# A change to a kernel

A Trainium2 kernel in Tile. Each change is traced through the code before it is run; then its result is given, and at the end why.

## The inputs

From the reference program:

~~~python
D_MODEL = 1024
BATCH = 1
SEQ = 512
DEPTH = 1
HEAD_DIM = 64
POOL_WINDOWS = (2, 4, 8, 16)
POOL_WIDTH = D_MODEL // 4
POOL_GROUP = POOL_WIDTH // len(POOL_WINDOWS)
RWKV_WIDTH = 3 * D_MODEL // 8
RWKV_HEADS = RWKV_WIDTH // HEAD_DIM
DECAY_LORA = 64
ICLR_LORA = 64
GATE_LORA = 128
VRES_LORA = 32
RWKV_GN_EPS = 64e-5
RWKV_COLS = 3 * RWKV_WIDTH + DECAY_LORA + ICLR_LORA + GATE_LORA
MLSTM_WIDTH = D_MODEL - POOL_WIDTH - RWKV_WIDTH
MLSTM_HEADS = MLSTM_WIDTH // HEAD_DIM
MLSTM_CONV = 4
MLSTM_CHUNK = 64
MLSTM_COLS = 4 * MLSTM_WIDTH + 2 * MLSTM_HEADS
D_MIX = POOL_WIDTH + RWKV_WIDTH + MLSTM_WIDTH
D_IN = POOL_WIDTH + RWKV_COLS + MLSTM_COLS
N_EXPERTS = 32
TOP_K = 4
D_FF = D_MODEL
SWIGLU_LIMIT = 7.0
SWIGLU_ALPHA = 1.702
MOE_BLOCK = 256
LN_EPS = 1e-5
DEEPNORM_ALPHA = (2 * DEPTH) ** 0.25
DEEPNORM_BETA = (8 * DEPTH) ** -0.25
kernel_name = 'hybrid_pool_rwkv7_mlstm_moe_deepnorm'
F32 = jnp.float32
~~~

The reference program's inputs, by name, type and shape:

~~~text
x: float32 [1, 512, 1024]
w_in: float32 [1, 1024, 3212]
pool_w: float32 [1, 4, 64, 64]
pool_scale: float32 [1, 256]
rwkv_mu: float32 [1, 1408]
rwkv_w0: float32 [1, 384]
rwkv_w2: float32 [1, 64, 384]
rwkv_a0: float32 [1, 384]
rwkv_a2: float32 [1, 64, 384]
rwkv_g2: float32 [1, 128, 384]
rwkv_kk_scale: float32 [1, 384]
rwkv_ka: float32 [1, 384]
rwkv_rk: float32 [1, 6, 64]
rwkv_lnx_g: float32 [1, 384]
rwkv_lnx_b: float32 [1, 384]
rwkv_v0: float32 [0, 384]
rwkv_v1: float32 [0, 1024, 32]
rwkv_v2: float32 [0, 32, 384]
mlstm_conv_w: float32 [1, 4, 768]
mlstm_conv_b: float32 [1, 768]
mlstm_b_i: float32 [1, 6]
mlstm_b_f: float32 [1, 6]
mlstm_norm_g: float32 [1, 384]
w_out: float32 [1, 1024, 1024]
ln1_g: float32 [1, 1024]
ln1_b: float32 [1, 1024]
router_w: float32 [1, 1024, 32]
router_b: float32 [1, 32]
w_gate_up: float32 [1, 32, 1024, 2048]
b_gate_up: float32 [1, 32, 2048]
w_down: float32 [1, 32, 1024, 1024]
b_down: float32 [1, 32, 1024]
ln2_g: float32 [1, 1024]
ln2_b: float32 [1, 1024]
~~~

## The kernel

This version passes the check below. Parts that the changes do not touch are left out, as marked.

~~~python
import math
from contextlib import ExitStack
import numpy as np
import concourse.bass as bass
import concourse.tile as tile
from concourse import mybir
import concourse._compat as _compat
def _warn_once_fixed(msg, *args, **kwargs):
    kwargs.pop("level", None)
_compat.warn_once_per_call_stack = _warn_once_fixed
_compat.log.warn_once_per_call_stack = _warn_once_fixed
try:
    bass.log.warn_once_per_call_stack = _warn_once_fixed
# ... lines 14 to 18 left out
I32 = mybir.dt.int32
U32 = mybir.dt.uint32
AF = mybir.ActivationFunctionType
OP = mybir.AluOpType
AX = mybir.AxisListType
PSUM = bass.MemoryType.PSUM
DRAM = bass.MemoryType.DRAM
T, D, NT, NK = 512, 1024, 4, 8
NE, FF = 32, 1024
KAPPA = math.exp(-0.5)
ALPHA = 2.0 ** 0.25
CAP = 96
OB = 104
PADROWS = 128
CONST_W = {}
def _consts():
    P = np.arange(128)
    cols = {}
    cols["ident"] = np.eye(128)
    strict = (P[:, None] < P[None, :]).astype(np.float64)
    incl = (P[:, None] <= P[None, :]).astype(np.float64)
    cols["mask2"] = np.concatenate([strict, incl], 1)
    cols["mneg"] = np.where(incl > 0, 0.0, -30000.0)
    cols["bd1"] = (P[:, None] // 64 == P[None, :] // 64).astype(np.float64)
    sel = np.zeros((128, 3, 128))
# ... lines 44 to 46 left out
    cols["sel"] = sel.reshape(128, 384)
    rc = np.zeros((128, 2, 16))
    rp = np.zeros((128, 2))
    for j in range(2):
        for h in range(2):
            w = (2, 4, 8, 16)[2 * j + h]
            rc[64 * h:64 * h + 64, j, :] = 1.0 / np.minimum(np.arange(16) + 1, w)
            rp[64 * h:64 * h + 64, j] = 1.0 / w
# ... lines 55 to 61 stand in the diff
    cols["bd2"] = (P[:, None] // 64 == np.arange(2)[None]).astype(np.float64)
    at, parts = {}, []
    n = 0
    for k, a in cols.items():
        at[k] = (n, a.shape[1])
        n += a.shape[1]
        parts.append(a)
    return np.concatenate(parts, 1).astype(np.float32), at
# ... lines 70 to 78 left out
WC = 520
class Trunk:
    def __init__(self, ctx, tc, a):
        self.ctx, self.tc, self.nc, self.a = ctx, tc, tc.nc, a
    def setup(self):
        nc, tc, a = self.nc, self.tc, self.a
        self.cp = cp = self.ctx.enter_context(tc.tile_pool(name="const", bufs=1))
        self.dp = self.ctx.enter_context(tc.tile_pool(name="dram", bufs=1, space=DRAM))
        self.ident = cp.tile([128, 128], F32, name="ident")
        nc.scalar.dma_start(self.ident, a["consts"][:, 0:128])
        self.C = cp.tile([128, CONSTS.shape[1] - 128], F32, name="cst")
        nc.scalar.dma_start(self.C, a["consts"][:, 128:])
        self.c = {k: self.C[:, o - 128:o - 128 + n] for k, (o, n) in CAT.items() if k != "ident"}
        self.wd = self.dp.tile([6, T], F32, name="wd")
        self.tab = self.dp.tile([NE * 512, 2], F32, name="tab")
        self.hd = self.dp.tile([T + PADROWS, D], F32, name="hd")
        self.yd = self.dp.tile([T + PADROWS, D], F32, name="yd")
    def params(self):
        nc, a, cp = self.nc, self.a, self.sp
        prow = cp.tile([NPR, 128], F32, name="prow")
        for key, src in (("mu", a["rwkv_mu"]), ("w0", a["rwkv_w0"]), ("a0", a["rwkv_a0"]),
# ... lines 100 to 102 left out
            s = bass.AP(tensor=src.tensor, offset=src.offset, ap=[[128, n], [1, 128]])
            nc.scalar.dma_start(prow[PAT[key]:PAT[key] + n], s)
        p = self.bank()
        nc.tensor.transpose(p[:, :NPR], prow, self.ident[:NPR, :NPR])
        self.pc = cp.tile([128, NPR], F32, name="pcol")
        nc.vector.tensor_copy(self.pc, p[:, :NPR])
        self.omm = cp.tile([128, 11], F32, name="omm")
        nc.vector.tensor_scalar(self.omm, self.col("mu", 0, 11), -1.0, 1.0, OP.mult, OP.add)
        self.half = cp.tile([128, 9], F32, name="half")
        for i, key in enumerate(("w0", "a0", "ka")):
            nc.vector.tensor_scalar(self.half[:, 3 * i:3 * i + 3], self.col(key, 0, 3), 0.5, None, OP.mult)
    def slot(self, tag, name, dt=F32):
        n, bufs = SLOTS[tag]
        return (self.vp if tag == "v" else self.gp).tile([128, n], dt, name=name, tag=tag, bufs=bufs)
    def col(self, key, j, n=1):
        return self.pc[:, PAT[key] + j:PAT[key] + j + n]
    def bank(self, tag="ps"):
        return self.ps.tile([128, 512], F32, name=tag, tag=tag, bufs=4 if tag == "ps" else 2)
    def split(self, src, hi, lo, eng=None):
        nc = self.nc
        nc.scalar.activation(hi, src, AF.Copy)
        return (eng or nc.vector).tensor_tensor(lo, src, hi, OP.subtract)
    def wtiles(self, k, n):
        return [self.wp.tile([128, WC], dt, name=nm, tag=nm, bufs=self.wbufs[nm])[:, :k * n].rearrange("p (k c) -> p k c", k=k)
                for nm, dt in (("wraw", F32), ("whi", F32R), ("wlo", F32R))]
    def bcast(self, t, src, n):
        return self.nc.scalar.dma_start(t, bass.AP(tensor=src.tensor, offset=src.offset, ap=[[0, 128], [1, n]]))
    def load_x(self):
        nc = self.nc
        self.xhi = [self.slot("x", f"xhi{q}", F32R)[:, :2048].rearrange("p (k t) -> p k t", k=4) for q in range(2)]
        self.xlo = [self.slot("x", f"xlo{q}", F32R)[:, :2048].rearrange("p (k t) -> p k t", k=4) for q in range(2)]
        xs = [None] * NT
        for half in range(2):
            c = slice(512 * half, 512 * half + 512)
            for i in range(NT):
                if half == 0 and i % 2 == 0:
                    x = self.slot("t", f"xraw{i}")
# ... lines 140 to 142 left out
        for k in range(NK):
            p = self.bank()
            for i in range(NT):
                nc.tensor.transpose(p[:, i * 128:(i + 1) * 128], xs[i][:, k * 128:(k + 1) * 128], self.ident)
            self.split(p, self.xhi[k // 4][:, k % 4], self.xlo[k // 4][:, k % 4])
    def load_w(self, c0, n, m, eng=None):
        src = self.a["w_in"].rearrange("(k p) c -> p k c", p=128)
        out = []
        for q in range(0, NK, m):
            raw, hi, lo = self.wtiles(m, n)
            self.nc.sync.dma_start(raw, src[:, q:q + m, c0:c0 + n])
            self.split(raw, hi, lo, eng)
# ... lines 155 to 167 left out
    def ml_vo(self):
        nc = self.nc
        s = self.sV1 = self.slot("t", "V1")
        self.V1 = s[:, :1560].rearrange("p (i h v) -> p i h v", i=NT, h=6)
        nc.gpsimd.memset(self.V1[:, :, :, 64:65], 1.0)
        s = self.slot("t", "so")
# ... lines 174 to 176 left out
        for q in range(3):
            w = self.load_w(2432 + 256 * q, 256, 2, nc.gpsimd)
            ps = [self.bank("pi" if i < 2 else "pm") for i in range(NT)]
            for k in range(NK):
                hi, lo = w[k]
                for i in range(NT):
                    t = slice(i * 128, i * 128 + 128)
# ... lines 184 to 187 left out
            for i in range(NT):
                p, V = ps[i], self.V1[:, i]
                v4 = lambda x: x.rearrange("p (h v) -> p h v", v=64)
                if q == 0:
                    nc.scalar.activation(V[:, 0:4, 0:64], v4(p[:, :256]), AF.Copy)
                elif q == 1:
                    nc.scalar.activation(V[:, 4:6, 0:64], v4(p[:, 0:128]), AF.Copy)
# ... lines 195 to 200 left out
    def ml_qk(self, js):
        nc = self.nc
        if 0 in js:
            self.cv = self.slot("v", "cv")
            qs, ks = self.sqk = self.slot("v", "qs"), self.slot("v", "ks")
            self.q2 = [qs[:, j * 512:j * 512 + 512] for j in range(3)]
            self.k2 = [ks[:, j * 512:j * 512 + 512] for j in range(3)]
        for j in js:
            p = self.inproj_T(1664 + 128 * j)
            x, th = (self.cv[:, (j % 2) * 1024 + 512 * z:(j % 2) * 1024 + 512 * z + 512] for z in range(2))
            nc.scalar.activation(x, p, AF.Identity, bias=self.col("cb", j), scale=self.col("cw", 18 + j))
            for s in range(1, 4):
                nc.vector.scalar_tensor_tensor(x[:, s:], p[:, :T - s], self.col("cw", 6 * (3 - s) + j), x[:, s:], OP.mult, OP.add)
            nc.scalar.activation(th, x, AF.Tanh, scale=0.5)
            nc.vector.scalar_tensor_tensor((self.q2 if j < 3 else self.k2)[j % 3], th, 1.0, x, OP.add, OP.mult)
    def ml_gates(self):
        nc = self.nc
        raw, hi, lo = self.wtiles(NK, 38)
        src = self.a["w_in"].rearrange("(k p) c -> p k c", p=128)
        bias = self.sp.tile([38, 1], F32, name="gbias")
        nc.gpsimd.memset(raw, 0.0)
        for o, c0, b in ((0, 3200, "mlstm_b_i"), (32, 3206, "mlstm_b_f")):
            nc.sync.dma_start(raw[:, :, o:o + 6], src[:, :, c0:c0 + 6])
            b = self.a[b]
            nc.scalar.dma_start(bias[o:o + 6], bass.AP(tensor=b.tensor, offset=b.offset, ap=[[1, 6], [1, 1]]))
# ... lines 226 to 244 left out
        nc.scalar.activation(ab, ab, AF.Exp, scale=-1.0)
        nc.scalar.activation(ab, ab, AF.Ln, bias=1.0)
# ... lines 247 to 283 left out
        nc.sync.dma_start(DW, bass.AP(tensor=self.wd.tensor, offset=self.wd.offset + i * 128, ap=[[0, 128], [T, 6], [1, 128]]))
# ... lines 285 to 364 left out
    def head_norm(self, src, dst, eps):
        nc, sm = self.nc, self.sp
        st = sm.tile([128, 6, 6], F32, name="bst", bufs=2)
# ... lines 368 to 377 left out
    def pool(self):
# ... lines 379 to 386 left out
        for j in range(2):
# ... lines 388 to 392 left out
            for step in range(2 + 2 * j):
                rows = slice(64, 128) if step == 1 + 2 * j else slice(0, 128)
# ... lines 395 to 412 left out
        nc.scalar.activation(dst, p, AF.Copy, scale=self.omm[:, j:j + 1])
# ... lines 414 to 437 left out
        self.rt = [sv[:, 1536:2048], sb[:, 1536:2048]]
# ... lines 439 to 456 left out
    def rwkv_prep(self, j):
# ... lines 458 to 464 left out
        kt, at, bt, u = s1[:, 0:512], s1[:, 1548:2060], nr, kk
# ... lines 466 to 476 left out
        nc.scalar.activation(E, cs, AF.Exp, scale=-KAPPA)
        nc.scalar.activation(Ei, cs, AF.Exp, scale=KAPPA)
# ... lines 479 to 499 left out
        rt = self.rt[j]
# ... lines 501 to 530 left out
    def rwkv_scores(self, j):
        nc, c = self.nc, self.c
        at, bt, kt, cj = self.pj[j]
        rt = self.rt[j]
        for i in range(NT):
            ti = slice(i * 128, i * 128 + 128)
            tm = self.sp.tile([128, 2, 2, 128], F32, name="mkv", tag="mkv", bufs=2)
            mab, mrb, yrk, _ = self.M[i]
            for hh in range(2):
                hd = 2 * j + hh
                rows = slice(64 * hh, 64 * hh + 64)
# ... lines 542 to 550 left out
            for hh in range(2):
                hd = 2 * j + hh
# ... lines 553 to 557 left out
    def rwkv_base(self):
        nc = self.nc
        sa, sb = self.slot("t", "ba"), self.slot("t", "bb")
# ... lines 561 to 566 left out
        for i in range(NT):
            for q in range(4):
                b = slice(32 * q, 32 * q + 32)
                src, dst = self.M[i][0][b, :, b], v24(dc)[b, 6 * i:6 * i + 6]
                nc.scalar.activation(dst, src, AF.Copy)
# ... lines 572 to 577 left out
        for t in range(31):
            v = pr[:, :(t + 1) * (31 - t)].rearrange("p (j s) -> p j s", j=t + 1)
            nc.vector.tensor_tensor(v, xb[:, 0:t + 1, t].unsqueeze(2).to_broadcast([96, t + 1, 31 - t]),
                                    mb[:, t, t + 1:].unsqueeze(1).to_broadcast([96, t + 1, 31 - t]), OP.mult)
# ... lines 582 to 587 left out
    def after(self, ins, what, how=mybir.DependencyClass.NoSync):
        self.tc.add_manual_dep(ins.ins, what.ins.name, mybir.DependencyInfo(how, mybir.DependencyReason.DATA),
                               reason="storage")
    def rwkv_base_out(self):
        nc = self.nc
        xtc, xc = self.base_out
        self.XT, self.X = [], []
        sx = self.slot("x", "X")
# ... lines 596 to 598 left out
        for q2 in range(2):
            s1 = self.slot("x", "XT")
            self.after(nc.gpsimd.memset(s1[:, :1536], 0.0), self.m_ins)
            for ii in range(2):
                i = 2 * q2 + ii
                XT = s1[:, ii * 768:ii * 768 + 768].rearrange("p (h t) -> p h t", h=6)
                X = sx[:, i * 384:i * 384 + 384].rearrange("p (h t) -> p h t", h=6)
                for q in range(4):
                    b = slice(32 * q, 32 * q + 32)
                    nc.scalar.activation(XT[b, :, b], xtc[b, 6 * i:6 * i + 6], AF.Copy)
                    if q < 2:
                        nc.vector.tensor_copy(X[b, :, b], xc[b, 6 * i:6 * i + 6])
                self.XT.append(XT)
                self.X.append(X)
        self.yb = sx
        p = self.bank()
        for i in range(NT):
            nc.tensor.transpose(p[:, i * 128:i * 128 + 128], self.bonT[:, i * 128:i * 128 + 128], self.ident)
        nc.scalar.activation(self.bon, p.rearrange("p (i j h) -> p i j h", i=NT, j=4)[:, :, 0:3, 0:2], AF.Copy)
    def rwkv_inv(self, i):
        nc = self.nc
        X, XT, M, R = self.X[i], self.XT[i], self.M[i][0], self.R[i]
# ... lines 621 to 626 left out
        for b in (0, 64):
            lo, hi = slice(b, b + 32), slice(b + 32, b + 64)
# ... lines 629 to 636 left out
            if b == 0:
# ... lines 638 to 640 left out
                nc.scalar.activation(X[hi, :, 0:32], p2[hi, :192].rearrange("p (h s) -> p h s", h=6), AF.Copy)
            nc.vector.tensor_copy(XT[lo, :, hi], p[lo, :192].rearrange("p (h s) -> p h s", h=6))
        lo, hi = slice(0, 64), slice(64, 128)
        p = self.bank()
        for h in range(6):
            nc.tensor.matmul(p[hi, h * 64:h * 64 + 64], M[lo, h, hi], X[lo, h], start=True, stop=True)
# ... lines 647 to 654 left out
        for g in range(2):
# ... lines 656 to 658 left out
            else:
                nc.scalar.activation(W[:, :, 3 * g:3 * g + 3], src, AF.Copy)
        p = self.bank()
        for j in range(3):
            nc.tensor.transpose(p[:, j * 128:j * 128 + 128], W[:, 0, 2 * j:2 * j + 2], self.ident)
        self.inv_ins = nc.vector.tensor_copy(AT, p[:, :384].rearrange("p (j t) -> p j t", j=3))
        return W, AT, U, R.rearrange("p h c -> p (h c)")
    def rwkv_chain(self, i, st, w):
# ... lines 667 to 671 left out
        else:
            p = self.bank()
            for j in range(3):
                nc.tensor.matmul(p[:, j * 128:j * 128 + 128], AT[:, j], st[:, j], start=True, stop=True)
            nc.vector.tensor_tensor(U, p[:, :384].rearrange("p (h v) -> p h v", h=6), W[:, 1], OP.add)
        sn = None
        if i < NT - 1:
            sn = self.Sb[i % 2]
            if i:
                for hh in range(2):
                    r = slice(64 * hh, 64 * hh + 64)
                    nc.vector.tensor_tensor(self.SF[r], self.H[r, :, i], st[r, :, r], OP.add)
# ... lines 684 to 686 left out
            for hh in range(2):
                r = slice(64 * hh, 64 * hh + 64)
                src = self.SF[r] if i else self.H[r, :, 0]
                nc.vector.tensor_tensor(self.SF[r], p[r, :384].rearrange("p (j v) -> p j v", j=3)[:, :, r], src, OP.add)
                nc.vector.tensor_tensor(sn[r, :, r], self.SF[r], self.Fs[r, :, i].unsqueeze(2).to_broadcast([64, 3, 64]), OP.mult)
        py = self.bank()
        for j in range(3):
            if i:
                nc.tensor.matmul(py[:, j * 128:j * 128 + 128], self.rt[j][:, i * 128:i * 128 + 128], st[:, j], start=True, stop=False)
# ... lines 696 to 700 left out
    def rwkv_post(self, i, w):
# ... lines 702 to 707 left out
        nc.scalar.activation(g, p[:, :384], AF.Copy)
        bon = self.bon[:, i].rearrange("p j h -> p (j h)")
        nc.gpsimd.tensor_tensor(v6(b), v6(self.Vt[:, i]), bon.unsqueeze(2).to_broadcast([128, 6, 64]), OP.mult)
# ... lines 711 to 715 left out
        nc.vector.tensor_tensor(yf, yf, b, OP.add)
        return yf
    def prod3(self, o, x, w, first, last):
        nc = self.nc
        nc.tensor.matmul(o, x[0], w[0], start=first, stop=False)
        nc.tensor.matmul(o, x[0], w[1], start=False, stop=False)
        nc.tensor.matmul(o, x[1], w[0], start=False, stop=last)
# ... lines 723 to 728 stand in the diff
            for t in ([slice(i * 128, i * 128 + 128) for i in range(NT)] if k == 0 else [slice(0, 512)]):
                src = self.M[t.start // 128][3] if k == 0 else self.yp if k == 1 else self.mm[:, k - 5]
                self.after(nc.scalar.activation(hi[:, t], src, AF.Copy), self.ml_ins)
                nc.gpsimd.tensor_tensor(lo[:, t], src, hi[:, t], OP.subtract)
            mix[k] = (hi, lo)
        self.res = []
        for q in range(2):
            s = self.slot("x", f"res{q}")
            for j in range(2):
# ... lines 738 to 741 left out
                self.res.append(r)
        for half in range(2):
            c0 = 512 * half
            ps = [self.bank("pi" if i < 2 else "pm") for i in range(NT)]
            for k in (0, 1, 5, 6, 7):
                raw, hi, lo = self.wtiles(1, 512)
                nc.sync.dma_start(raw[:, 0], self.a["w_out"][k * 128:k * 128 + 128, c0:c0 + 512])
                self.split(raw, hi, lo, nc.gpsimd)
                for i in range(NT):
                    t = slice(i * 128, i * 128 + 128)
                    self.prod3(ps[i], [z[:, t] for z in mix[k]], [hi[:, 0], lo[:, 0]], k == 0, k == 7)
            for i in range(NT):
                r = self.res[i][:, c0:c0 + 512]
                self.gate_ins = nc.vector.scalar_tensor_tensor(r, r, ALPHA, ps[i], OP.mult, OP.add)
    def out_second_weights(self):
        nc = self.nc
        s = [self.slot("x" if q < 2 else "t", f"wo{q}", F32R) for q in range(3)]
        self.wo = [[(s[q][:, 512 * z:512 * z + 512], s[q][:, 1024 + 512 * z:1536 + 512 * z]) for z in range(2)] for q in range(3)]
        for z in range(2):
            for q, k in enumerate((2, 3, 4)):
                raw = self.wp.tile([128, WC], F32, name="wraw", tag="wraw", bufs=self.wbufs["wraw"])[:, :512]
                nc.sync.dma_start(raw, self.a["w_out"][k * 128:k * 128 + 128, 512 * z:512 * z + 512])
                hi, lo = self.wo[q][z]
                self.after(nc.scalar.activation(hi, raw, AF.Copy), self.gate_ins)
                nc.gpsimd.tensor_tensor(lo, raw, hi, OP.subtract)
        s = self.slot("t", "ln1")
        self.lng, self.lnb = s[:, 0:1024], s[:, 1024:2048]
        for t, n in ((self.lng, "ln1_g"), (self.lnb, "ln1_b")):
            src = self.a[n]
            d = nc.scalar.dma_start(t, bass.AP(tensor=src.tensor, offset=src.offset, ap=[[0, 128], [1, D]]))
# ... lines 772 to 780 stand in the diff
        nc = self.nc
        st = sm.tile([128, 2, 6], F32, name="lst", bufs=2)
        mv = sm.tile([128, 8], F32, name="lmv", bufs=2)
        for q in range(2):
            nc.vector.bn_stats(st[:, q], r[:, 512 * q:512 * q + 512])
        nc.vector.bn_aggr(mv[:, 0:2], st)
        nc.vector.tensor_scalar(mv[:, 2:3], mv[:, 1:2], 1e-5, None, OP.add)
        self.rsqrt(mv[:, 3:4], mv[:, 2:3], mv[:, 4:5])
        nc.vector.scalar_tensor_tensor(mv[:, 5:6], mv[:, 0:1], -1.0, mv[:, 3:4], OP.mult, OP.mult)
        for q in range(2):
            c = slice(512 * q, 512 * q + 512)
            nc.scalar.activation(r[:, c], r[:, c], AF.Identity, bias=mv[:, 5:6], scale=mv[:, 3:4])
            nc.vector.tensor_tensor(r[:, c], r[:, c], g[:, c], OP.mult)
            (nc.gpsimd if q else nc.vector).tensor_tensor(r[:, c], r[:, c], b[:, c], OP.add)
# ... lines 795 to 801 stand in the diff
        t = slice(i * 128, i * 128 + 128)
        r = self.res[i]
        for half in range(2):
            cs = slice(512 * half, 512 * half + 512)
            p = self.bank("pi")
            for q in range(3):
                self.prod3(p, [z[:, q] for z in mr], self.wo[q][half], q == 0, q == 2)
            nc.vector.tensor_tensor(r[:, cs], p, r[:, cs], OP.add)
        self.layer_norm(sp, r, self.lng, self.lnb)
# ... lines 811 to 821 stand in the diff
                nc.tensor.transpose(p[:, k * 128:k * 128 + 128], r[:, (4 * q + k) * 128:(4 * q + k) * 128 + 128], self.ident)
            nc.scalar.activation(hT[:, 4 * q:4 * q + 4], p.rearrange("p (k t) -> p k t", k=4), AF.Copy)
        p = self.bank()
# ... lines 825 to 881 stand in the diff
        nc.gpsimd.memset(self.onesb, 1.0)
        self.trib = sp.tile([128, 128], BF, name="trib")
        nc.vector.tensor_copy(self.trib, c["mask2"][:, 0:128])
        m = sp.tile([128, NT, NE], F32, name="mk")
# ... lines 886 to 929 stand in the diff
        self.nchunk = 0
        self.mw = ctx.enter_context(tc.tile_pool(name="moe", bufs=1, reuse_waits="tile"))
        self.ring = ctx.enter_context(tc.tile_pool(name="ring", bufs=1, reuse_waits="tile"))
        self.mps = ctx.enter_context(tc.tile_pool(name="mps", bufs=1, space=PSUM))
    def moe_biases(self):
        nc, mw, b = self.nc, self.mw, self.a["b_gate_up"]
        raw = mw.tile([128, 2304], F32, name="glu")
        src = lambda q, w: bass.AP(tensor=b.tensor, offset=b.offset + 1024 * q, ap=[[2048, NE], [w, 1024 // w], [1, w]])
        for q in range(2):
            for s in range(2):
                nc.scalar.dma_start(raw[64 * s:64 * s + 64, 512 * q:512 * q + 512], src(q, 512))
            nc.scalar.dma_start(raw[:, 1024 + 256 * q:1280 + 256 * q], src(q, 256))
        hi = mw.tile([128, 1536], F32R, name="bhi")
        lo = mw.tile([128, 512], F32R, name="blo")
        nc.scalar.activation(hi, raw[:, 0:1536], AF.Copy)
        nc.vector.tensor_tensor(hi[64:128, 0:1024], raw[64:128, 0:1024], hi[64:128, 0:1024], OP.subtract)
        nc.vector.tensor_tensor(lo, raw[:, 1024:1536], hi[:, 1024:1536], OP.subtract)
        self.b0 = [hi[:, 0:512], hi[:, 512:1024]]
        self.b2 = [hi[:, 1024:1536], lo]
    def chunk(self):
# ... lines 950 to 954 left out
        else:
            w = self.slot(tag, "wc")[:, 0:2048]
        return w, (self.m_ins if tag == "r" else self.ring_ins) if self.nchunk <= 18 else None
    def load(self, dst, src, gate):
        i = self.nc.sync.dma_start(dst, src)
        if gate is not None:
            self.after(i, gate)
    def load_gu(self, e):
        out = []
        for k in range(NK):
            w, gate = self.chunk()
            self.load(w, self.a["w_gate_up"][e, k * 128:(k + 1) * 128], gate)
            out.append(w)
        return out
    def load_dn(self, e):
        out = []
        for k in range(0, NK, 2):
            w, gate = self.chunk()
            self.load(w.rearrange("p (k c) -> p k c", k=2), self.a["w_down"][e, k * 128:(k + 2) * 128].rearrange("(k p) c -> p k c", p=128), gate)
            out += [w[:, 0:1024], w[:, 1024:2048]]
        return out
    def expert_gather(self, e):
        x = self.mw.tile([128, D], F32, name="xg", bufs=2)
        self.nc.gpsimd.indirect_dma_start(out=x[0:CAP], out_offset=None, in_=self.hd,
                                          in_offset=bass.IndirectOffsetOnAxis(ap=self.gidx[:, e:e + 1], axis=0))
# ... lines 980 to 982 left out
    def expert_xT(self, e, x):
        nc = self.nc
        xT = self.mw.tile([128, NK, CAP], F32, name="xT", bufs=2)
        for q in range(2):
            p = self.tbank()
            for k in range(4):
                nc.tensor.transpose(p[:, k * CAP:k * CAP + CAP], x[0:CAP, (4 * q + k) * 128:(4 * q + k) * 128 + 128], self.ident[0:CAP, 0:CAP])
            nc.scalar.activation(xT[:, 4 * q:4 * q + 4], p[:, :4 * CAP].rearrange("p (k t) -> p k t", k=4), AF.Copy)
        sel = self.mw.tile([128, 2, 128], F32R, name="sel", bufs=2)
        nc.vector.tensor_scalar(sel[:, 0], self.c["bsel0"], 2.0 * e, None, OP.is_equal)
        nc.vector.tensor_scalar(sel[:, 1], self.c["bsel2"], 4.0 * e, None, OP.is_equal)
# ... lines 994 to 1013 left out
    def swiglu(self, p):
# ... lines 1015 to 1017 left out
        for o, n, g, l in ((0, 512, p[0], p[1]), (512, 256, p[2][:, 0:256], p[2][:, 256:512])):
            c = slice(o, o + n)
# ... lines 1020 to 1025 left out
    def swiglu_T(self, t):
        nc = self.nc
        aT = self.mw.tile([128, 6, 128], F32, name="aT", bufs=2)
        for z0, n in ((0, 4), (4, 2)):
            p = self.tbank()
            for z in range(n):
                nc.tensor.transpose(p[:, z * 128:z * 128 + 128], t[:, (z0 + z) * 128:(z0 + z) * 128 + 128], self.ident)
            nc.scalar.activation(aT[:, z0:z0 + n], p[:, 0:128 * n].rearrange("p (z t) -> p z t", z=n), AF.Copy)
        return aT
    def dn(self, e, aT, wd):
# ... lines 1036 to 1048 left out
        for g, p in enumerate((p0, p2)):
            n = 512 >> g
            o = self.mw.tile([128, n], F32, name=f"eo{g}")
            nc.scalar.activation(o, p, AF.Copy, scale=self.gate[:, g, e:e + 1])
            sts.append(nc.gpsimd.indirect_dma_start(out=self.yd.rearrange("t (c f) -> (t c) f", f=n),
                                                    out_offset=bass.IndirectOffsetOnAxis(ap=self.sidx[:, g, e:e + 1], axis=0),
                                                    in_=o, in_offset=None, compute_op=OP.add))
        self.tc.declare_no_dep(sts[1].ins, sts[0].ins, reason="rows of other slots")
# ... lines 1057 to 1059 left out
    def experts(self):
# ... lines 1061 to 1065 left out
        for e in range(NE):
# ... lines 1067 to 1069 left out
            for k in range(NK):
                self.gu_mm(p, k, t, w[k])
                if k == 3:
                    if e + 1 < NE:
# ... lines 1074 to 1076 left out
                    if e + 2 < NE:
# ... lines 1078 to 1083 left out
    def overflow(self):
        nc, tc = self.nc, self.tc
        most = nc.values_load(self.mxi[0:1, 0:1], min_val=0, max_val=T)
        with tc.If(most > CAP):
            with ExitStack() as ctx:
                pool = ctx.enter_context(tc.tile_pool(name="ov", bufs=1))
                wp = ctx.enter_context(tc.tile_pool(name="ovw", bufs=4))
# ... lines 1091 to 1101 stand in the diff
        tb = pool.tile([OB, 2], F32, name="otb")
        nc.sync.dma_start(tb, self.tab.rearrange("(e s) c -> e s c", e=NE)[de, s0:s0 + OB].rearrange("o s c -> (o s) c"))
        ti = pool.tile([OB, 1], I32, name="oti")
        nc.vector.tensor_copy(ti, tb[:, 0:1])
        x = pool.tile([OB, D], F32, name="ox")
        nc.gpsimd.indirect_dma_start(out=x, out_offset=None, in_=self.hd, in_offset=bass.IndirectOffsetOnAxis(ap=ti[:, 0:1], axis=0))
        bb = pool.tile([1, 2 * D], F32, name="obb")
        nc.sync.dma_start(bb, a["b_gate_up"][de])
        def flip(src, name):
            dst = pool.tile([128, NK, OB], F32, name=name)
            for q in range(2):
                p = ps.tile([128, 512], F32, name="otr", tag="otr", bufs=2)
                for k in range(4):
                    nc.tensor.transpose(p[:, k * OB:k * OB + OB], src[:, (4 * q + k) * 128:(4 * q + k) * 128 + 128], self.ident[0:OB, 0:OB])
                nc.vector.tensor_copy(dst[:, 4 * q:4 * q + 4], p[:, :4 * OB].rearrange("p (k t) -> p k t", k=4))
            return dst
        def product(xT, w, n, b):
            p = [ps.tile([OB, 512], F32, name=f"op{q}") for q in range(n // 512)]
            for k in range(NK):
                wt = wp.tile([128, 2 * D], F32, name="ow")[:, :n]
# ... lines 1122 to 1128 left out
        p = product(flip(x, "oxT"), a["w_gate_up"], 2 * D, bb)
        act = pool.tile([OB, D], F32, name="oact")
# ... lines 1131 to 1139 left out
        p = product(flip(act, "oaT"), a["w_down"], D, None)
        o = pool.tile([OB, D], F32, name="oo")
        for q in range(2):
            nc.vector.tensor_scalar(o[:, 512 * q:512 * q + 512], p[q], tb[:, 1:2], None, OP.mult)
        nc.gpsimd.indirect_dma_start(out=self.yd, out_offset=bass.IndirectOffsetOnAxis(ap=ti[:, 0:1], axis=0),
                                     in_=o, in_offset=None, compute_op=OP.add)
    def tail(self, out):
        nc, tc, a = self.nc, self.tc, self.a
        with tc.tile_pool(name="tail", bufs=1, reuse_waits="tile") as tp:
            g = tp.tile([128, D], F32, name="g2")
            b = tp.tile([128, D], F32, name="b2")
            self.bcast(g, a["ln2_g"], D)
            self.bcast(b, a["ln2_b"], D)
            for i in range(NT):
                t = slice(i * 128, i * 128 + 128)
                r = tp.tile([128, D], F32, name="yt", bufs=4)
                nc.sync.dma_start(r, self.yd[t])
                self.layer_norm(tp, r, g, b)
                (nc.scalar if i % 2 else nc.sync).dma_start(out[t], r)
def trunk(tc, a, out):
    nc = tc.nc
    with ExitStack() as ctx:
        t = Trunk(ctx, tc, a)
        t.setup()
        t.nring, t.wbufs = 1, dict(wraw=2, whi=3, wlo=3)
        with ExitStack() as c0:
            t.gp = c0.enter_context(tc.tile_pool(name="gp", bufs=1))
            with ExitStack() as c1:
                t.sp = c1.enter_context(tc.tile_pool(name="small", bufs=1))
                t.wp = c1.enter_context(tc.tile_pool(name="wp", bufs=1))
                t.vp = c1.enter_context(tc.tile_pool(name="vp", bufs=1))
                t.ps = c1.enter_context(tc.tile_pool(name="psum", bufs=1, space=PSUM))
# ... lines 1172 to 1189 left out
                st = None
                for i in range(NT):
                    st = t.rwkv_chain(i, st, w[i])
# ... lines 1193 to 1195 left out
                a, st = {}, None
                for i in range(NT + 2):
                    if i < NT:
                        a[i] = t.ml_scores(i)
                    if 0 < i <= NT:
                        st = t.ml_state(i - 1, a[i - 1], st)
                    if i > 1:
                        t.ml_out(i - 2, a[i - 2])
                m = [t.rwkv_post(i, w[i]) for i in range(NT)]
                t.out_first()
                t.out_second_weights()
                for i in range(NT + 1):
                    if i < NT:
                        t.out_second(i, m[i])
# ... lines 1210 to 1215 stand in the diff
        t.overflow()
        t.tail(out)
NAMES = ['x', 'w_in', 'pool_w', 'pool_scale', 'rwkv_mu', 'rwkv_w0', 'rwkv_w2', 'rwkv_a0', 'rwkv_a2', 'rwkv_g2',
         'rwkv_kk_scale', 'rwkv_ka', 'rwkv_rk', 'rwkv_lnx_g', 'rwkv_lnx_b', 'mlstm_conv_w', 'mlstm_conv_b',
         'mlstm_b_i', 'mlstm_b_f', 'mlstm_norm_g', 'w_out', 'ln1_g', 'ln1_b', 'router_w', 'router_b',
         'w_gate_up', 'b_gate_up', 'w_down', 'b_down', 'ln2_g', 'ln2_b']
def kernel(**inputs):
# ... lines 1223 to 1225 left out
    arrays = {n: np.ascontiguousarray(np.asarray(inputs[n])[0]) for n in NAMES}
    arrays["consts"] = CONSTS
    args = {n: nc.dram_tensor(n, a.shape, mybir.dt.from_np(a.dtype), kind="ExternalInput").ap() for n, a in arrays.items()}
    out = nc.dram_tensor("out", (T, D), F32, kind="ExternalOutput").ap()
# ... lines 1230 to 1232 left out
    return r.results[0]["out"].reshape(1, T, D)
~~~

## The check

Each version is built for the chip and then run in the instruction-level simulator with its race detector on. The run must end, and the outputs must be finite and agree with the reference within bounds. A version can fail by a data race, a semaphore race, a deadlock, NaN or inf, wrong values, a read of memory that it has not written, or a refusal by the build. The simulator fills memory that was never written with NaN and refuses most reads of bytes that still belong to an earlier tile. Tile gives a tile its slot at its first write; tiles of one tag take their slots in the order in which the code first writes them, while other ready work may be reordered; a deadlock over slots is found when the kernel is built. The race detector takes semaphore waits and drains, with what follows from them, as order. Queue order serves between TensorE's matmuls and transposes, except in the row-tile case below; on another engine it does not order a compute instruction's write after an earlier compute instruction's read, whatever the distance. It also counts as data races, when nothing orders them, two engines on one PSUM bank and 32-partition quadrant, reads included; two matmuls from different row tiles of one tiling mode into one bank and quadrant; and two Pool instructions in which different Q7 cores both read or both write the same 16 partitions, the cores being counted from each operand's start partition. A wait on an engine's compute instruction covers its earlier compute instructions. Most reads of SBUF or PSUM bytes last written under another tensor's name are refused, padding included.

## Change 1, to the kernel above

~~~diff
--- before.py
+++ after.py
@@ -55,7 +55,9 @@
     cols["rc"] = rc.reshape(128, 32)
     cols["rp"] = rp
     cols["iota32"] = np.tile(np.arange(32)[None], (128, 1))
-    cols["tok"] = P[:, None] + 128 * np.arange(4)[None]
+    cols["iota96"] = np.tile(np.arange(CAP)[None], (128, 1))
+    cols["tok"] = P[:, None] + 128 * np.arange(4)[None] - T
+    cols["pad"] = T + P[:, None]
     cols["cq"] = np.stack([P // 64, P // 32], 1)
     cols["bsel0"] = P[:, None] % 64 - P[None, :] // 64
     cols["bsel2"] = P[:, None] - P[None, :] // 32
@@ -723,6 +725,7 @@
     def out_first(self):
         nc = self.nc
         sl = [self.slot("v", f"mix{q}", F32R) for q in range(3)]
+        self.bdn = sl[2][:, 1024:2048]
         mix = {}
         for n, k in enumerate((0, 1, 5, 6, 7)):
             hi, lo = (sl[z // 4][:, z % 4 * 512:z % 4 * 512 + 512] for z in (2 * n, 2 * n + 1))
@@ -772,9 +775,13 @@
             self.after(d, self.gate_ins)
         self.rw = self.sp.tile([128, NK, NE], F32, name="rw")
         nc.scalar.dma_start(self.rw, self.a["router_w"].rearrange("(k p) e -> p k e", p=128))
-        self.bdn = self.sp.tile([128, 256], F32, name="bdn")
         b = self.a["b_down"]
-        nc.scalar.dma_start(self.bdn, bass.AP(tensor=b.tensor, offset=b.offset, ap=[[256, 4], [D, NE], [1, 256]]))
+        for q in range(2):
+            raw = self.wp.tile([128, WC], F32, name="wraw", tag="wraw", bufs=self.wbufs["wraw"])[0:96, :512]
+            nc.scalar.dma_start(raw, bass.AP(tensor=b.tensor, offset=b.offset + 512 * q, ap=[[0, 3], [D, NE], [1, 512]]))
+            hi = self.bdn[0:96, 512 * q:512 * q + 512]
+            nc.scalar.activation(hi, raw, AF.Copy)
+            nc.vector.tensor_tensor(hi[64:96], raw[64:96], hi[64:96], OP.subtract)
         self.rb = self.sp.tile([128, NE], F32, name="rb")
         self.bcast(self.rb, self.a["router_b"], NE)
     def layer_norm(self, sm, r, g, b):
@@ -795,7 +802,7 @@
     def out_second(self, i, mixr):
         nc, sp, c = self.nc, self.sp, self.c
         mr = [self.wp.tile([128, WC], F32R, name=nm, tag=nm, bufs=self.wbufs[nm])[:, :384].rearrange("p (k t) -> p k t", k=3) for nm in ("whi", "wlo")]
-        p = self.bank("pm")
+        p = self.bank()
         for k in range(3):
             nc.tensor.transpose(p[:, k * 128:k * 128 + 128], mixr[:, k * 128:k * 128 + 128], self.ident)
         self.split(p[:, :384].rearrange("p (k t) -> p k t", k=3), mr[0], mr[1])
@@ -811,11 +818,10 @@
         nc.scalar.dma_start(self.hd[t], r)
     def out_route(self, i):
         nc, sp, c = self.nc, self.sp, self.c
-        t = slice(i * 128, i * 128 + 128)
         r = self.res[i]
         s = self.slot("t", "hT")
         hT = s[:, 0:1024].rearrange("p (k t) -> p k t", k=NK)
-        ah = s[:, 1024:2048]
+        S = s[:, 1024:1408].rearrange("p (k s) -> p k s", k=4)
         for q in range(2):
             p = self.bank()
             for k in range(4):
@@ -825,57 +831,58 @@
         for k in range(NK):
             o = 32 * (k % 4)
             nc.tensor.matmul(p[o:o + 32, 0:128], self.rw[:, k], hT[:, k], start=(k < 4), stop=(k >= 4))
-        z = sp.tile([128, 2, 2, 128], F32, name="mkv", tag="mkv", bufs=2).rearrange("p a b c -> p (a b) c")
-        lt, oh, ge = z[:, 0], *(z[:, q].rearrange("p (k e) -> p k e", k=4) for q in (1, 2))
+        z = sp.tile([128, 2, 2, 128], F32, name="mkv", tag="mkv", bufs=2).rearrange("p a b c -> p (a b c)")
+        lt, oh, V = z[:, 0:128], (z[:, 128:256].rearrange("p (k e) -> p k e", k=4)), z[:, 256:512].rearrange("p (k c) -> p k c", k=4)
         nc.vector.tensor_copy(lt, p[:, 0:128])
         p = self.bank()
         nc.tensor.transpose(p[:, 0:128], lt, self.ident)
-        lg = sp.tile([128, NE], F32, name="lg", bufs=2)
+        lg = sp.tile([128, NE + 32], F32, name="lg", bufs=2)
+        v8, nm, sm, val, lg = lg[:, 32:40], lg[:, 40:41], lg[:, 41:42], lg[:, 44:48], lg[:, 0:32]
         nc.vector.reduce_sum(lg, p[:, 0:128].rearrange("p (c e) -> p e c", c=4), axis=AX.X)
         nc.vector.tensor_tensor(lg, lg, self.rb, OP.add)
-        v8 = sp.tile([128, 8], F32, name="v8", bufs=2)
         i8 = sp.tile([128, 8], U32, name="i8", bufs=2)
         nc.vector.max(v8, lg)
         nc.vector.max_index(i8, v8, lg)
-        rt = sp.tile([128, 32], F32, name="rt", bufs=4)
-        idx, ex, dest = rt[:, 0:4], rt[:, 4:8], rt[:, 8:12]
-        pay = rt[:, 16:24].rearrange("p (k c) -> p k c", k=4)
-        nm, sm = rt[:, 12:13], rt[:, 13:14]
+        idx, gate, dest = (self.ro[:, i, 4 * q:4 * q + 4] for q in range(3))
         nc.vector.tensor_copy(idx, i8[:, 0:4])
-        nc.vector.tensor_scalar(nm, v8[:, 0:1], -1.0, None, OP.mult)
-        nc.scalar.activation(ex, v8[:, 0:4], AF.Exp, bias=nm, accum_out=sm)
-        nc.vector.reciprocal(sm, sm)
-        nc.vector.tensor_scalar(pay[:, :, 1], ex, sm, None, OP.mult)
-        nc.vector.tensor_copy(pay[:, :, 0], c["tok"][:, i:i + 1].to_broadcast([128, 4]))
         nc.vector.tensor_tensor(oh, c["iota32"].unsqueeze(1).to_broadcast([128, 4, NE]), idx.unsqueeze(2).to_broadcast([128, 4, NE]), OP.is_equal)
         nc.vector.reduce_sum(self.mk[i], oh.rearrange("p k e -> p e k"), axis=AX.X)
         nc.vector.tensor_copy(self.mkb[i], self.mk[i])
-        nc.gpsimd.tensor_tensor(ge, oh, pay[:, :, 1].unsqueeze(2).to_broadcast([128, 4, NE]), OP.mult)
         p = self.bank()
         for ii in range(i):
             nc.tensor.matmul(p[:, :NE], self.onesb, self.mkb[ii], start=(ii == 0), stop=False)
         nc.tensor.matmul(p[:, :NE], self.trib, self.mkb[i], start=(i == 0), stop=True)
-        nc.vector.tensor_tensor(oh, oh, p[:, :NE].unsqueeze(1).to_broadcast([128, 4, NE]), OP.mult)
-        nc.vector.reduce_sum(dest, oh, axis=AX.X)
-        nc.vector.scalar_tensor_tensor(dest, idx, 512.0, dest, OP.mult, OP.add)
-        di = sp.tile([128, 4], I32, name="di", bufs=4)
-        nc.vector.tensor_copy(di, dest)
+        nc.vector.tensor_scalar(nm, v8[:, 0:1], -1.0, None, OP.mult)
+        nc.scalar.activation(gate, v8[:, 0:4], AF.Exp, bias=nm, accum_out=sm)
+        nc.vector.reciprocal(sm, sm)
+        nc.vector.tensor_scalar(gate, gate, sm, None, OP.mult)
+        nc.gpsimd.tensor_tensor(V[:, :, 32:64], oh, gate.unsqueeze(2).to_broadcast([128, 4, NE]), OP.mult)
+        nc.vector.tensor_tensor(V[:, :, 0:32], oh, p[:, :NE].unsqueeze(1).to_broadcast([128, 4, NE]), OP.mult)
+        nc.vector.reduce_sum(dest, V[:, :, 0:32], axis=AX.X)
+        nc.vector.tensor_tensor(S, c["iota96"].unsqueeze(1).to_broadcast([128, 4, CAP]), dest.unsqueeze(2).to_broadcast([128, 4, CAP]), OP.is_equal)
+        nc.vector.tensor_scalar(val, dest, -1.0, c["tok"][:, i:i + 1], OP.mult, OP.add)
+        nc.vector.tensor_tensor(V[:, :, 0:32], oh, val.unsqueeze(2).to_broadcast([128, 4, NE]), OP.mult)
+        p = self.bank()
         for k in range(4):
-            st = nc.gpsimd.indirect_dma_start(out=self.tab, out_offset=bass.IndirectOffsetOnAxis(ap=di[:, k:k + 1], axis=0),
-                                              in_=pay[:, k], in_offset=None)
-            for o in self.tabw:
-                self.tc.declare_no_dep(st.ins, o.ins, reason="rows of another slot")
-            self.tabw.append(st)
-        nc.vector.reduce_sum(lt[:, 0:NE], ge.rearrange("p k e -> p e k"), axis=AX.X)
-        nc.vector.tensor_copy(ge, lt[:, 0:NE].unsqueeze(1).to_broadcast([128, 4, NE]))
-        p = self.bank()
-        nc.tensor.transpose(p[:, 0:128], z[:, 2], self.ident)
-        nc.scalar.activation(lt, p[:, 0:128], AF.Copy)
-        for q in range(4):
-            p, k, f = self.bank(), slice(32 * q, 32 * q + 32), slice(256 * q, 256 * q + 256)
-            nc.tensor.matmul(p[:, 0:256], lt[k], self.bdn[k], start=True, stop=True)
-            nc.vector.scalar_tensor_tensor(ah[:, f], r[:, f], ALPHA, p[:, 0:256], OP.mult, OP.add)
-        nc.scalar.dma_start(self.yd[t], ah)
+            nc.tensor.matmul(p[0:CAP, 0:64], S[:, k], V[:, k], start=(k == 0), stop=(k == 3))
+        nc.vector.tensor_tensor(self.tt, p[0:CAP, 0:64], self.tt, OP.add)
+        nc.vector.reduce_sum(lt[:, 0:NE], V[:, :, 32:64].rearrange("p k e -> p e k"), axis=AX.X)
+        nc.vector.tensor_copy(lt[:, 32:96].rearrange("p (q e) -> p q e", q=2), lt[:, 0:NE].unsqueeze(1).to_broadcast([128, 2, NE]))
+        self.init.append((r, s[:, 1024:2048], lt[:, 0:96]))
+    def out_init(self, i):
+        nc = self.nc
+        r, ah, G = self.init[i]
+        p = self.bank()
+        nc.tensor.transpose(p[0:96, 0:128], G, self.ident)
+        GT = self.sp.tile([96, 128], F32R, name="GT", bufs=2)
+        nc.scalar.activation(GT, p[0:96, 0:128], AF.Copy)
+        nc.vector.tensor_tensor(GT[32:64], p[32:64, 0:128], GT[32:64], OP.subtract)
+        for q in range(2):
+            f = slice(512 * q, 512 * q + 512)
+            p = self.bank()
+            nc.tensor.matmul(p, GT, self.bdn[0:96, f], start=True, stop=True)
+            nc.vector.scalar_tensor_tensor(ah[:, f], r[:, f], ALPHA, p, OP.mult, OP.add)
+        nc.scalar.dma_start(self.yd[i * 128:i * 128 + 128], ah)
     def routing_setup(self):
         nc, sp, c = self.nc, self.sp, self.c
         self.onesb = sp.tile([128, 128], BF, name="onesb")
@@ -886,44 +893,37 @@
         mb = sp.tile([128, NT, NE], BF, name="mkb")
         self.mk = [m[:, i] for i in range(NT)]
         self.mkb = [mb[:, i] for i in range(NT)]
-        self.tabw = []
-        s = self.slot("t", "tabi")
-        v = s[0:NE, 0:1024].rearrange("p (s c) -> p s c", c=2)
-        nc.gpsimd.iota(v[:, :, 0], pattern=[[0, 4], [1, 128]], base=T, channel_multiplier=0, allow_small_or_imprecise_dtypes=True)
-        nc.gpsimd.memset(v[:, :, 1], 0.0)
-        nc.gpsimd.dma_start(self.tab.rearrange("(e s) c -> e (s c)", e=NE), s[0:NE, 0:1024])
-        nc.gpsimd.memset(s[:, 1024:2048], 0.0)
-        nc.gpsimd.dma_start(self.hd[T:T + PADROWS], s[:, 1024:2048])
-        nc.gpsimd.dma_start(self.yd[T:T + PADROWS], s[:, 1024:2048])
+        self.ro = self.cp.tile([128, NT, 12], F32, name="ro")
+        self.init = []
+        self.tt = sp.tile([CAP, 64], F32, name="tt")
+        nc.gpsimd.memset(self.tt, 0.0)
+        nc.vector.tensor_scalar(self.tt[:, 0:32], self.tt[:, 0:32], c["pad"][0:CAP], None, OP.add)
+        s = self.slot("t", "zero")
+        nc.gpsimd.memset(s[:, 0:1024], 0.0)
+        nc.gpsimd.dma_start(self.hd[T:T + PADROWS], s[:, 0:1024])
+        nc.gpsimd.dma_start(self.yd[T:T + PADROWS], s[:, 0:1024])
     def tables(self):
-        nc, sp, cp, c = self.nc, self.sp, self.cp, self.c
-        tt = sp.tile([NE, CAP, 2], F32, name="tt")
-        nc.scalar.dma_start(tt, self.tab.rearrange("(e s) c -> e s c", e=NE)[:, 0:CAP])
-        rep = self.slot("t", "rep")[0:NE, :640].rearrange("p (z t) -> p z t", z=5)
-        nc.vector.tensor_copy(rep[:, 0, 0:CAP], tt[:, :, 0])
-        for z in range(2):
-            nc.vector.tensor_copy(rep[:, 1 + z].rearrange("p (h t) -> p h t", h=2), tt[:, 0:64, z].unsqueeze(1).to_broadcast([NE, 2, 64]))
-            self.ring_ins = nc.vector.tensor_copy(rep[:, 3 + z].rearrange("p (c t) -> p c t", c=4), tt[:, 64:96, z].unsqueeze(1).to_broadcast([NE, 4, 32]))
-        p = self.bank()
-        for z in range(5):
-            n = 128 if z else CAP
-            nc.tensor.transpose(p[0:n, 32 * z:32 * z + 32], rep[:, z, 0:n], self.ident[:NE, :NE])
+        nc, cp, c = self.nc, self.cp, self.c
         self.gidx = cp.tile([CAP, NE], I32, name="gidx")
         self.sidx = cp.tile([128, 2, NE], I32, name="sidx")
         self.gate = cp.tile([128, 2, NE], F32, name="gate")
-        nc.vector.tensor_copy(self.gidx, p[0:CAP, 0:NE])
+        nc.vector.tensor_copy(self.gidx, self.tt[:, 0:32])
+        p = self.bank()
+        for g, n in enumerate((64, 32)):
+            for o in range(0, 128, n):
+                nc.tensor.matmul(p[o:o + n, 64 * g:64 * g + 64], self.ident[0:CAP, 64 * g:64 * g + n], self.tt, start=True, stop=True)
         for g in range(2):
-            o = 32 + 64 * g
+            o = 64 * g
             nc.vector.tensor_scalar(self.sidx[:, g], p[:, o:o + 32], 2.0 + 2 * g, c["cq"][:, g:g + 1], OP.mult, OP.add)
-            nc.vector.tensor_copy(self.gate[:, g], p[:, o + 32:o + 64])
+            self.ring_ins = nc.vector.tensor_copy(self.gate[:, g], p[:, o + 32:o + 64])
         p = self.bank()
         for i in range(NT):
             nc.tensor.matmul(p[:, :NE], self.onesb, self.mkb[i], start=(i == 0), stop=(i == NT - 1))
         self.cnti = cp.tile([128, NE], I32, name="cnti")
         nc.vector.tensor_copy(self.cnti, p[:, :NE])
-        mx = sp.tile([128, 1], F32, name="mx")
+        self.mxi = cp.tile([128, 1], I32, name="mxi")
+        mx = self.sp.tile([128, 1], F32, name="mx")
         nc.vector.reduce_max(mx, p[:, :NE], axis=AX.X)
-        self.mxi = cp.tile([128, 1], I32, name="mxi")
         nc.vector.tensor_copy(self.mxi, mx)
     def moe_pools(self, ctx):
         tc = self.tc
@@ -1091,11 +1091,27 @@
                 ps = ctx.enter_context(tc.tile_pool(name="ovp", bufs=1, space=PSUM))
                 one = pool.tile([1, OB], F32, name="one1")
                 nc.vector.memset(one, 1.0)
+                self.overflow_table(pool)
                 with tc.For_i(0, NE, 1) as e:
                     n = nc.values_load(self.cnti[0:1, bass.ds(e, 1)], min_val=0, max_val=T)
                     for b in range((T - CAP) // OB):
                         with tc.If(n > CAP + b * OB):
                             self.overflow_block(pool, wp, ps, one, e, CAP + b * OB)
+    def overflow_table(self, pool):
+        nc, c = self.nc, self.c
+        v = pool.tile([NE, 512, 2], F32, name="otab")
+        nc.gpsimd.iota(v[:, :, 0], pattern=[[0, 4], [1, 128]], base=T, channel_multiplier=0, allow_small_or_imprecise_dtypes=True)
+        nc.gpsimd.memset(v[:, :, 1], 0.0)
+        nc.sync.dma_start(self.tab.rearrange("(e s) c -> e s c", e=NE), v)
+        pay = pool.tile([128, NT, 4, 2], F32, name="opay")
+        at = pool.tile([128, NT, 4], I32, name="oat")
+        nc.vector.tensor_scalar(pay[:, :, :, 0], c["tok"].unsqueeze(2).to_broadcast([128, NT, 4]), float(T), None, OP.add)
+        nc.vector.tensor_copy(pay[:, :, :, 1], self.ro[:, :, 4:8])
+        nc.vector.scalar_tensor_tensor(at, self.ro[:, :, 0:4], 512.0, self.ro[:, :, 8:12], OP.mult, OP.add)
+        for i in range(NT):
+            for k in range(4):
+                nc.gpsimd.indirect_dma_start(out=self.tab, out_offset=bass.IndirectOffsetOnAxis(ap=at[:, i, k:k + 1], axis=0),
+                                             in_=pay[:, i, k], in_offset=None)
     def overflow_block(self, pool, wp, ps, one, e, s0):
         nc, a = self.nc, self.a
         de = bass.ds(e, 1)
@@ -1210,6 +1226,8 @@
                     if i:
                         t.out_route(i - 1)
                 t.tables()
+                for i in range(NT):
+                    t.out_init(i)
             with ExitStack() as c2:
                 t.moe_pools(c2)
                 t.experts()
~~~

### Trace

1. Hunks in order.
 - Constants: adds `iota96` (96 columns), `pad` (1 column), and shifts `tok` by -T.
 - `out_first`: `self.bdn` becomes columns 1024:2048 of the third "v" slot, F32R.
 - `out_second_weights`: fills bdn rows 0:96 through two "wraw" tiles and splits off a low part in rows 64:96.
 - `out_second`: its transpose bank moves from tag "pm" to "ps".
 - `out_route`: the "mkv" tile is cut into lt, oh and V; `S` goes into the hT slot; DRAM scatters are replaced by four one-hot matmuls added into `self.tt`; the bias product is deferred through `self.init`.
 - `out_init`: new; transposes G, splits it into `GT`, multiplies by bdn, writes ah, stores to yd.
 - `routing_setup`: `ro`, `init` and `tt` are set up; the table initialisation goes.
 - `tables`: slot replication by identity matmuls.
 - Overflow: the DRAM table is built only under the `If`.
 - Driver: `out_init(0..3)` runs after `tables()`.

2. Table arithmetic. `tt[:, 0:32]` starts as 0 plus `pad`, so row s holds 512+s. A route sets `val` to dest*(-1) + tok, which is token-512-dest. The matmul of S (dest equal to s) with `oh * val` adds token-512-s in row s. The sum is the token number. Can dest beyond 95 do harm? S is then all zero, so the pair is dropped, which leaves it to the overflow path. The values agree.

3. Order inside V. `V[:, :, 0:32]` first holds oh times the rank from PSUM, is reduced to dest, then is rewritten as `oh * val`. V[32:64] is written by Pool from `oh` and `gate`, both in SBUF, so Pool has no PSUM operand. V columns are 256:512 of z, apart from lt (0:128) and oh (128:256). Both halves are written before the matmul reads `V[:, k]`; Tile adds the waits.

4. bdn storage. Mix pieces are z = 0..9 with `sl[z // 4]` and offset `z % 4 * 512`; sl[2] holds z = 8, 9 in columns 0:1024. Is 1024:2048 within the slot? Piece z = 3 already uses sl[0] up to 2048 under the same tag, so the width suffices. Rows 0:96 are written by the Copy and 64:96 by the subtraction, and the matmul reads only `self.bdn[0:96, f]`. Source pattern [[0,3],[D,32],[1,512]] gives 96 rows of 512, matching `raw`. A repeated source is harmless.

5. Split product. GT rows 0:32 and 64:96 hold the high part, 32:64 the low part; bdn rows 0:32 and 32:64 hold high, 64:96 low. The sum is hi·hi + lo·hi + hi·lo. The subtraction has one PSUM input and one SBUF input, both starting at partition 32, within the Trainium skill's limit of one PSUM tensor input for a VectorE instruction.

6. Replication in `tables`. For g = 0, n = 64 gives outputs at partitions 0 and 64; for g = 1, n = 32 gives 0, 32, 64, 96. Does a later start=True erase the g = 0 results in the same bank? By the Trainium skill's PSUM page, the first-matmul flag clears written-bits, not data, and none of these groups accumulates further. All contractions start at partition 0, so no two row tiles meet. This stands.

7. Lifetimes of what `self.init` keeps. The route ends with `self.init.append((r, s[:, 1024:2048], lt[:, 0:96]))`. The third entry is a view of z, because `lt, oh, V = z[:, 0:128], ...`. The tile z comes from `sp.tile([128, 2, 2, 128], F32, name="mkv", tag="mkv", bufs=2)`: two slots. Its last reader used to be inside the same route, in the transposed `z[:, 2]` and the `lt[k]` matmuls. Now the last reader is `nc.tensor.transpose(p[0:96, 0:128], G, self.ident)` in `out_init(i)`.
 Run of the slots: earlier `rwkv_scores` tiles have finished their reads. Route 0 takes slot A at `nc.vector.tensor_copy(lt, p[:, 0:128])`; route 1 takes slot B. Route 2 needs a third tile, so it needs A back. A is released only after all accessors of route 0's z, including the transpose in `out_init(0)`.

8. Can `out_init(0)` run before route 2's copy? In the code it follows route 3 and `tables()`. Its data, G of route 0, is ready early, so reordering is the only possible escape. Its first instruction writes a fresh `p = self.bank()`, tag "ps", four slots. Tiles of that tag are first written in code order. Route 2's "ps" tiles stand before it: two for hT, one for the logits, then the one for `nc.tensor.transpose(p[:, 0:128], lt, self.ident)`. That last write reads lt of route 2, which is not yet written because z has no slot.
 So route 2's copy waits for slot A; A waits for `out_init(0)`'s transpose; that transpose waits its turn in "ps" behind route 2's lt transpose; and that waits for the copy. This is a closed cycle, independent of timing. Extra "ps" banks would not open it, since the bank order itself blocks.

9. The same pattern on tag "t". The hT slot s of each route is also held, as `s[:, 1024:2048]` is written in `out_init`. Four such slots are needed together, besides "ln1" and "wo2". The buffer count of "t" is in left-out lines, so no verdict rests on it. `GT` with two buffers is used and released within each `out_init`; nothing holds it.

10. The "ps" change in `out_second`. The bank is read by the split at once and released, and its mixr input does not come from a later route. Alone it forms no cycle.

11. Overflow. `pay` restores the token by adding T to `tok`; `at` is idx*512 + dest. `ro` is in the const pool, so it outlives the inner context, and all twelve columns of each route are written: idx, gate, dest. The DMA that initialises tab and the scatters are ordered as accesses to `self.tab`. `overflow_block` reads tab afterwards. No missing writer appears.

12. Weighing. Arithmetic, operand rules and storage of bdn hold on the printed lines. The two-buffer "mkv" tile, kept across all routes for `out_init`, gives a cycle certain on every schedule, and slots are settled while the kernel is built, before any race or value could be seen. The forecast is a deadlock found at the third route.

Verdict before the run: it deadlocks (chance of passing: 6 in 100).

### Result

The version deadlocked.

~~~text
DeadlockException: Deadlock detected!
Tile wc_3931 (needed by I-3932, InstDMACopy from kernel.py::959) is waiting for a slot of tag 'r' of pool 'gp' (bufs=10); all of that tag's slots are held by wc_3838, wc_3840, wc_3842, wc_3844, wc_3846, wc_3848, wc_3850, wc_3852, wc_3909, wc_3911.
Tile mkv_3620 (needed by I-3621, InstTensorCopy from kernel.py::836) is waiting for a slot of tag 'mkv' (without tag= or offset=, a tile's tag is its name) of pool 'small' (bufs=2); all of that tag's slots are held by mkv_3397, mkv_3508.
If the tiles on a line above must be live at the same time, raise bufs= for their tag or give some of them another tag.
[cut]
~~~

## Trying a fix

Steps 7 and 8 found this: `mkv_3397` and `mkv_3508` are routes 0 and 1 holding both slots, and `mkv_3620` is route 2's z. The full tag 'r' likely follows from it; the message is cut. G needs storage already kept until `out_init`: the spent `hT` columns.

~~~diff
--- before.py
+++ after.py
@@ -867,7 +867,8 @@
             nc.tensor.matmul(p[0:CAP, 0:64], S[:, k], V[:, k], start=(k == 0), stop=(k == 3))
         nc.vector.tensor_tensor(self.tt, p[0:CAP, 0:64], self.tt, OP.add)
-        nc.vector.reduce_sum(lt[:, 0:NE], V[:, :, 32:64].rearrange("p k e -> p e k"), axis=AX.X)
-        nc.vector.tensor_copy(lt[:, 32:96].rearrange("p (q e) -> p q e", q=2), lt[:, 0:NE].unsqueeze(1).to_broadcast([128, 2, NE]))
-        self.init.append((r, s[:, 1024:2048], lt[:, 0:96]))
+        G = s[:, 0:96]
+        nc.vector.reduce_sum(G[:, 0:NE], V[:, :, 32:64].rearrange("p k e -> p e k"), axis=AX.X)
+        nc.vector.tensor_copy(G[:, 32:96].rearrange("p (q e) -> p q e", q=2), G[:, 0:NE].unsqueeze(1).to_broadcast([128, 2, NE]))
+        self.init.append((r, s[:, 1024:2048], G))
     def out_init(self, i):
         nc = self.nc
~~~

Every accessor of z now lies inside its own route, so two "mkv" slots suffice. G overwrites `hT` only after the logit matmuls, apart from `ah` at 1024:2048, and adds no bytes. The main risk is tag "t", whose count is not printed: four hT slots stay held, though "ln1" and "wo2" end with `out_second(3)`, before routes 2 and 3. A hidden later fault in the new tables or overflow path also weighs. Chance of passing: 77 in 100.

The patched version passed the check.

The run confirms that with G in `s[:, 0:96]` the four routes get through two "mkv" slots, and that tag "t" has enough slots; the "r" wait is gone too. The patch cures the fault for the check, was not run on a chip, and gives up no part of the change: G already depended on the logit matmuls. Whether the overflow branch ran is not shown.

## Why change 1 failed

The deciding rule is Tile's: a slot returns only after all accessors of its tile, and tiles of one tag are first written in code order, so a deferred reader can stand behind the write that waits for it. Before the change, each route read its "mkv" tile for the last time before the next route's code, so a release never needed a later route's bank.

On a chip. The build stops while the instructions are being ordered, so no program exists and nothing reaches a chip.

The trace in hindsight. Steps 7 and 8 decided it.

Step 9 is false in part: "Four such slots are needed together, besides "ln1" and "wo2"". `wo2` and `ln1` are last read in `out_second(3)`, which stands before routes 2 and 3 in the code; so both can be released before the fourth hT is first written.

Step 9's doubt about tag "t" rested on left-out lines. The patched version holds the same four `s` slots, so that tag suffices there. Its pass also settles for the check the doubts on bdn, `tt`, `GT` and the replication matmuls that it keeps; whether its overflow branch ran is not shown.

To carry over. When a change defers a tile's last read past the first writes of later tiles of its tag, count the tiles of that tag that stay live against `bufs=`, and check whether the deferred reader must itself wait, through its data or through the write order of another tag, for the write that lacks a slot.
